# A change to a kernel

A Trainium2 kernel in raw Bass. Each change is traced through the code before it is run; then its result is given, and at the end why.

## The inputs

From the reference program:

~~~python
D_MODEL = 1024
BATCH = 1
SEQ = 512
DEPTH = 2
CHUNK = 64
N_META = 16
N_A = DEPTH // 2
N_B = DEPTH - N_A
D_FF = 2816
POOL_WINDOWS = (2, 4, 8, 16)
N_POOL_GROUPS = len(POOL_WINDOWS)
POOL_GROUP = D_MODEL // N_POOL_GROUPS
N_HEADS = 8
QK_NOPE = 64
QK_ROPE = 32
V_HEAD = 64
KV_RANK = 256
Q_RANK = 384
ROPE_THETA = 10000.0
Q_BLOCK = 128
EPS = 1e-6
DEPTH_2 = 1
HEAD_DIM = 64
W_ATTN = N_HEADS * HEAD_DIM
C_CONF = D_MODEL // 2
CONF_WIDTH = 31
C_SC = D_MODEL // 2
SC_WIDTH = 3
N_BRANCH = 3
D_FF_2 = ((8 * D_MODEL + 2) // 3 + 255) // 256 * 256
BLOCK_Q = 128
SPLIT_SIZES = (W_ATTN, W_ATTN, W_ATTN, C_CONF, C_CONF, C_SC, C_SC, C_SC, N_BRANCH * D_MODEL)
SPLIT_IDX = tuple(int(i) for i in np.cumsum(SPLIT_SIZES)[:-1])
N_IN = int(sum(SPLIT_SIZES))
_drawn_inputs = setup_inputs
def setup_inputs(seed=0):
    out = dict(first_inputs(seed))
    for name, value in second_inputs(seed + 1).items():
        if name != "x":
            out[name + "_2"] = value
    return out
def setup_inputs(seed=0):
    import zlib
    import numpy as np
    out = dict(_drawn_inputs(seed))
    spreads = {}
    factors = {'kv_in_norm': 3.573,
     'kv_latent_norm': 3.584,
     'q_latent_norm': 4.994,
     'q_norm_g_2': 7.58,
     'k_norm_g_2': 7.648,
     'conf_dw_b_2': 5.107,
     'conf_ln_g_2': 3.375,
     'conf_ln_b_2': 8.0,
     'gate_b_2': 8.0}
    for name, (base, spread) in spreads.items():
        noise = np.random.default_rng([zlib.crc32(name.encode()), seed]).standard_normal(out[name].shape)
        drawn = base * np.exp(spread * noise) if base else spread * noise
        out[name] = __import__('jax').numpy.asarray(drawn.astype(out[name].dtype))
    for name, factor in factors.items():
        out[name] = (out[name] * factor).astype(out[name].dtype)
    return out
~~~

## The kernel

This version passes the check below. Parts that the changes do not touch are left out, as marked.

~~~python
# ... lines 1 to 3 stand in the diff
from concourse import mybir
F32 = mybir.dt.float32
F32R = mybir.dt.float32r
ALU = mybir.AluOpType
ACT = mybir.ActivationFunctionType
AX_X = mybir.AxisListType.X
P = 128
D = 1024
KD = D // P
SEQ = 512
NT = SEQ // P
NMETA = 16
T1 = SEQ + NMETA
HALF = T1 // 2
CUT = SEQ // 2
XROW = {T1: 272, SEQ: SEQ // 2}
FF = 2816
PAIRS = (2, 3, 3, 3)
FMAX = 2 * max(PAIRS)
KP = KD // 2
NH, DN, DR, DV = 8, 64, 32, 64
# ... lines 25 to 32 left out
CW = 512
CT = CW // P
CONV, SCW = 31, 3
BRANCHES = (0, 2, 1)
RING = 5
# ... lines 38 to 43 stand in the diff
TURN = (3, 1, 2, 0)
POOL_W = (2, 4, 8, 16)
C_ID, C_NTRI, C_NONE, C_ONE, C_HEAD, C_MASK = (i * P for i in range(6))
C_MAIN = 6 * P
BAND = 2 * P
# ... lines 49 to 70 left out
    def at(self, eng, name):
        return self.value[eng, name] if self.known else 1
# ... lines 73 to 85 left out
    def __init__(self, stage, j, raw=None, add=None):
        self.stage, self.j, self.raw, self.add = stage, j, raw, add
def units():
# ... lines 89 to 93 left out
    def ffn(f):
        for part, pairs in enumerate(PAIRS):
            st = f"gu{f}{part}"
            for it in range(pairs):
                base, order = len(out), turns(part, it)
# ... lines 99 to 126 left out
U0 = {}
# ... lines 128 to 162 left out
LAST_BANKS = {("T", NH - 1, 2): 4, ("T", NH - 1, 3): 5, ("V", NH - 2, 0): 0}
PT_ROW, PT_HEAD = 3 * P, 13 * P
WO_AHEAD = 3
def mla_order():
    steps = [(h, i) for h in range(NH) for i in range(NT)]
    queries = {(0, 0): 2, (0, 1): 3, (1, 1): 4, (2, 1): 5, (3, 1): 6, (4, 1): 7}
    order = [("Q", 0, 0), ("Q", 1, 0)]
    for n, (hd, i) in enumerate(steps):
# ... lines 171 to 179 left out
        if i == 0 and hd >= 3 and hd % 2:
            order.append(("V", hd - 3, 0))
        if (hd, i) in queries:
            order.append(("Q", queries[hd, i], 0))
    last = NH - 1
    return order + [("p", last, 3), ("T", last, 1), ("W", 0, 0), ("T", last, 2),
                    ("T", last, 3), ("high", last, 0), ("W", 1, 0), ("V", last - 1, 0), ("o", last - 1, 0), ("W", 2, 0)]
# ... lines 187 to 197 stand in the diff
def program(nc, w, out, C):
    C.start()
    at = C.at
    ctx = ExitStack()
    with ctx:
# ... lines 203 to 206 left out
        def place(name, shape, dt=F32, at=None):
            size = int(np.prod(shape[1:])) * 4
            size = (size + 31) // 32 * 32
            if at is None:
                at = top[0]
                top[0] += size
                assert top[0] <= limit, (name, top[0], limit)
            return nc.alloc_sbuf_tensor_at(name, list(shape), dt, offset=at)
# ... lines 215 to 231 left out
        spH_at = top[0]
# ... lines 233 to 244 left out
        zs = zone(KD * SEQ * 4)
# ... lines 246 to 266 left out
        za = zx
# ... lines 268 to 290 left out
        prob = place("prob", [P, 4, T1], F32, z1 + 4 * T1 * 4)
        hbw = CONV - 1 + SEQ
        scw = SCW - 1 + SEQ
        zk = za + 2 * CT * SEQ * 4
        zc = zk + 2 * CT * SEQ * 4
# ... lines 296 to 311 stand in the diff
        hscale = place("hscale", [P, SEQ], F32R, z1 + 5 * T1 * 4)
        maskR = place("maskR", [P, 2, P], F32R, zs + (NT * CW + SEQ + tri[NT]) * 4)
        assert NT * CW + SEQ + tri[NT] + 2 * P <= KD * SEQ
        conv = place("conv", [P, CT, SEQ], F32, zc)
        hcr = place("hcr", [P, CT, SEQ], F32, zc + CT * SEQ * 4)
        q2 = place("q2", [P, CT, SEQ], F32, zk)
        k2 = place("k2", [P, CT, SEQ], F32, zk + CT * SEQ * 4)
        o2 = q2
        o2L = place("o2L", [P, CT, SEQ], F32R, zk)
        o2H = place("o2H", [P, CT, SEQ], F32R, zk + CT * SEQ * 4)
# ... lines 322 to 330 left out
        mgL = place("mgL", [P, KD - 2, SEQ], F32R, zc)
        mgL2 = place("mgL2", [P, 2, SEQ], F32R, zx + KD * SEQ * 8 + xbytes[SEQ])
        def merged_low(d):
            return mgL[:, d, :] if d < KD - 2 else mgL2[:, d - KD + 2, :]
        zt = place("zt", [P, NT + 1, D], F32, zx + 2 * xbytes[T1])
        bands = place("bands", [P, len(POOL_W), BAND], F32, zx + 2 * xbytes[T1] + FMAX * T1 * 8)
        zout = [(t, min(t + ZSTEP, T1)) for t in range(0, T1, ZSTEP)]
# ... lines 338 to 349 stand in the diff
        none_ = cst[:, C_NONE:C_NONE + P]
        ones = cst[:, C_ONE:C_ONE + P]
        hsum = cst[:, C_HEAD:C_HEAD + P]
        mask = cst[:, C_MASK:C_MASK + P]
        def pairs(ap):
# ... lines 355 to 361 stand in the diff
            at = hd % 3 * PT_HEAD + j * PT_ROW
            return pT[:, at + j * P:at + SEQ]
        def pt_column(hd, i):
            at = hd % 3 * PT_HEAD + i * P
            return pT[:, at:at + (i + 1) * PT_ROW].rearrange("p (j q) -> p j q", j=i + 1)[:, :, 0:P]
# ... lines 367 to 370 left out
        def flat(s):
            return ps[:, 2 * s:2 * s + 2, :].rearrange("p c n -> p (c n)")
        def f32(ap):
            return ap.bitcast(F32)
# ... lines 375 to 384 left out
        pe_done = sem("pe_done")
        dve_done = sem("dve_done")
        act_done = sem("act_done")
# ... lines 388 to 406 left out
        def _(sp):
            def load_x(k):
                sp.dma_start(h[:, k:k + 2, :], w["tokens"][:, k:k + 2, :]).then_inc(s_x[k // 2], 16)
            def load(src):
                r = next_load[0]
                next_load[0] += 1
                if r >= RAW:
                    for u in USERS[r - RAW]:
                        if UNITS[u].raw is None:
                            sp.wait_ge(dve_done, at("dve", f"sum:{u}"))
                        else:
                            sp.wait_ge(h_done, u + 1)
                            if u in BY_DVE:
                                sp.wait_ge(dve_done, at("dve", f"low:{u}"))
                            else:
                                sp.wait_ge(lo_in[u % RING], 16 * SLOT_ADDS[u])
# ... lines 423 to 428 left out
            def load_ffn(f):
                gate, up, down = ffn_weights(f)
                row = 0
                for part, n in enumerate(PAIRS):
                    for it in range(n):
                        c = (row + 2 * it) * P
                        pieces = (((gate, 0), (gate, 1), (up, 0), (up, 1)) if part == it == 0 else
                                  ((gate, 0), (up, 0), (up, 1), (gate, 1)))
                        for i, (wt, e) in enumerate(pieces):
                            load(kpart(wt, e * KP, KP, c, c + 2 * P))
                            if f == part == it == 0 and i < 3:
# ... lines 440 to 442 left out
                                else:
                                    sp.dma_start(cst[:, :], w["consts"]).then_inc(s_c, 16)
# ... lines 445 to 448 left out
            sp.dma_start(gains[:, :], w["gains"]).then_inc(s_g, 16)
            load_ffn(0)
            sp.dma_start(bands[:, :, :], w["bands"]).then_inc(s_b, 16)
# ... lines 452 to 456 left out
            sp.wait_ge(dve_done, at("dve", f"up:gu1{len(PAIRS) - 1}:{PAIRS[-1] - 1}"))
            sp.dma_start(tab[:, :, :], w["tables"]).then_inc(s_t, 16)
# ... lines 459 to 472 left out
            for e in range(4):
                load_pair(SEC["qk"[e // 2]] + 2 * (e % 2) * P)
                if e == 1:
                    sp.wait_ge(dve_done, at("dve", f"up:gu3{len(PAIRS) - 1}:{PAIRS[-1] - 1}"))
                    sp.dma_start(heads[0:HROWS, :], w["heads"]).then_inc(s_h, 16)
# ... lines 478 to 494 left out
            for k in range(KD - 1):
                sp.wait_ge(dve_done, at("dve", f"h:f4out:{k}"))
                sp.dma_start(out[k], x2[:, k, :]).then_inc(s_out, 16)
            for c, name in enumerate(("h:f4out:half", f"h:f4out:{KD - 1}")):
                half = slice(c * SEQ // 2, (c + 1) * SEQ // 2)
                sp.wait_ge(dve_done, at("dve", name))
                sp.dma_start(out[KD - 1][:, half], x2[:, KD - 1, half]).then_inc(s_out, 16)
            sp.wait_ge(s_out, 16 * (KD + 1))
        @block.gpsimd
        def _(pool):
            given = [0]
            def lows(upto):
                while given[0] < min(upto, NUNITS):
                    u = given[0]
                    given[0] += 1
                    if UNITS[u].raw is None or u in BY_DVE:
                        continue
                    pool.wait_ge(n_done, ADDS[u])
                    nc.gpsimd.dma_start(wL[:, u % RING, :], raw[:, UNITS[u].raw % RAW, :],
                                        accum_op=ALU.add).then_inc(lo_in[u % RING], 16)
# ... lines 515 to 521 stand in the diff
                C.tick("pe", name)
            def free(s):
                if owner[s]:
                    eng, ev = owner[s]
                    pe.wait_ge({"dve": dve_done, "act": act_done}[eng], at(eng, ev))
            def ahead(n):
                return TURN[(count[0] + n) % SLOTS]
            def group(name, reader=None, s=None):
                if s is None:
                    s = ahead(0)
                    count[0] += 1
                free(s)
                owner[s] = reader or ("dve", "rd:" + name)
                C.slot[name] = s
                return s
            def product(s, T, wcol, sl, rhs, start, stop):
                aH_, aL_ = rhs
                parts = [(0, CUT), (CUT, T1)] if T == T1 else [(0, T)]
                wh, wl = wH[:, sl, wcol:wcol + P], wL[:, sl, wcol:wcol + P]
# ... lines 541 to 547 stand in the diff
            def weights(u):
                if UNITS[u].raw is None or u in BY_DVE:
                    pe.wait_ge(dve_done, at("dve", f"low:{u}"))
                else:
                    pe.wait_ge(h_done, u + 1)
# ... lines 553 to 562 left out
            def stats(name, s, src, lhs, ev):
                pe.wait_ge(dve_done, at("dve", ev))
                for n, ap in enumerate(src):
                    T = ap.shape[1]
                    cuts = [(0, CUT), (CUT, T1)] if T == T1 else [(0, T)]
                    for c, (a, b) in enumerate(cuts):
                        to = CUT if T == T1 and c == 0 else 0
                        ins = nc.tensor.matmul(ps[:, 2 * s + c, to:to + b - a], lhs, ap[:, a:b],
                                               start=n == 0, stop=n == len(src) - 1,
                                               skip_group_check=True)
# ... lines 573 to 582 left out
            def first_iteration(f):
# ... lines 584 to 598 left out
                for p, only in runs:
# ... lines 600 to 603 left out
                    for j, k in ([(j, k) for k in range(KP) for j in range(2)] if p == "g1" else
# ... lines 605 to 607 left out
                        if what == "g" and j == 0:
                            pe.wait_ge(dve_done, at("dve", f"xp:f{f}:{4 * e + k}"))
# ... lines 610 to 612 left out
                        for q, (lhs, x) in enumerate(((wh, bH), (wh, bL), (wl, bH))):
                            for half in range(2):
                                ins = nc.tensor.matmul(ps[:, 2 * s + half, 0:TH], lhs, x[:, b + half, k, :],
                                                       start=e == k == q == 0,
                                                       stop=e == 1 and k == KP - 1 and q == 2,
                                                       skip_group_check=True)
# ... lines 619 to 622 left out
            def ffn(f):
# ... lines 624 to 628 left out
                for part, n in enumerate(PAIRS):
                    st = f"gu{f}{part}"
                    for it in range(n):
# ... lines 632 to 637 left out
                        for i, p in enumerate(turns(part, it)):
# ... lines 639 to 645 left out
                            elif p == 6:
                                s = x
                                pe.wait_ge(act_done, at("act", f"{st}:{it}:c1"))
                            elif p == 3:
                                s = y
                                pe.wait_ge(act_done, at("act", f"{st}:{it}:c5"))
# ... lines 652 to 816 left out
            def clear(b):
                if readers[b]:
                    eng, ev = readers[b]
                    pe.wait_ge({"dve": dve_done, "act": act_done}[eng], at(eng, ev))
# ... lines 821 to 843 left out
            for what, hd, i in mla_order():
# ... lines 845 to 848 left out
                if what == "Q":
# ... lines 850 to 852 left out
                    b0, _ = banks(f"uq:{hd}", ("dve", f"rd:uq:{hd}"))
                    for k in range(KQ):
                        if hd == 0:
                            pe.wait_ge(dve_done, at("dve", f"rd:dq:{k}"))
# ... lines 857 to 863 left out
                if what == "W":
                    if hd == 0:
                        pe.wait_ge(dve_done, at("dve", f"ol{NH - 4}"))
# ... lines 867 to 870 left out
                if what == "S":
                    b0, b1 = banks(name, ("act", f"mla:e{hd}:{i}"), 2 if w > BANK else 1)
                    if i == 0:
                        pe.wait_ge(act_done, at("act", f"kcat{hd}"))
                        pe.wait_ge(dve_done, at("dve", f"qcat{hd}"))
# ... lines 876 to 880 left out
                elif what == "T":
                    pe.wait_ge(dve_done, at("dve", f"mla:p{hd}:{i}"))
                    b0, _ = banks(name, ("act", f"mla:t{hd}:{i}"), 1, LAST_BANKS.get((what, hd, i)))
# ... lines 884 to 890 left out
                else:
                    pe.wait_ge(act_done, at("act", f"mla:t{hd + 1}:{NT - 1}"))
                    b0, _ = banks(name, ("dve", f"ol{hd}"), 1, LAST_BANKS.get((what, hd, i)))
                    for j in range(NT):
                        for e in range(2):
                            rows, cols = slice(e * DV, (e + 1) * DV), slice((hd + e) * DV, (hd + e + 1) * DV)
                            nc.tensor.matmul(b0[rows, j * P:], vreal[:, j, cols], pt_row(hd + e, j),
                                             start=j == 0, stop=False, skip_group_check=True)
                    pe.wait_ge(act_done, at("act", f"mla:h{hd + 1}"))
                    for e in range(2):
                        rows, cols = slice(e * DV, (e + 1) * DV), slice((hd + e) * DV, (hd + e + 1) * DV)
                        ins = nc.tensor.matmul(b0[rows, :], vmeta[:, cols], pmT[:, e, :],
                                               start=False, stop=True, skip_group_check=True)
                done(ins, name)
            pe.wait_ge(dve_done, at("dve", f"ol{NH - 2}"))
            for d in range(KD):
                if d >= WO_AHEAD:
                    group(f"wo:{d}", None, TURN[d % SLOTS])
                else:
                    owner[TURN[d]] = "dve", f"rd:wo:{d}"
# ... lines 911 to 919 stand in the diff
                for k in ks:
                    if kwait and f == 0:
                        pe.wait_ge(dve_done, at("dve", f"xl:{kwait}:{4 * e + k}"))
                    ins = product(s, SEQ, k * 2 * P + f * P, (u + e) % RING, xs(4 * e + k),
                                  e == 0 and k == 0, e == 1 and k == 3)
                if 3 not in ks:
                    return
                if e == 1:
                    done(ins, f"{stage}:{2 * n + f}")
                elif f == 1:
                    done(ins, f"{stage}:u{u}")
            def mpair(u, stage, n, kwait=None, stats_of=None):
                for e in range(2):
                    if e and stats_of is not None:
                        head_stats(stats_of)
                    for ks in ((range(3), [3]) if kwait and e else (range(4),)):
                        for f in range(2):
                            quarter(u, stage, n, e, f, kwait, ks)
            def head_stats(n):
                for f in range(2 * n, 2 * n + 2):
                    pe.wait_ge(dve_done, at("dve", f"sql:qk:{f}"))
                    for e, part in enumerate((sqH, sqL)):
                        ins = nc.tensor.matmul(ps[0:2 * NH, 1, :], maskR[:, 0, f * 2 * NH:(f + 1) * 2 * NH],
                                               part[:, f % 2, :], start=f == e == 0, stop=f == NH - 1 and e == 1,
                                               skip_group_check=True)
                    done(ins, f"st:qk:{f}")
            def head_scales(a, b):
                for f in range(a, b):
                    pe.wait_ge(dve_done, at("dve", "hr" if f < 3 else f"qkn{f - 3}"))
                    done(nc.tensor.matmul(ps[:, f % 3 * 2 + 3, :], headsR[0:HROWS, f * P:(f + 1) * P],
                                          hscale[0:HROWS, :], start=True, stop=True), f"hr:{f}")
            for n in range(4):
# ... lines 952 to 956 left out
                if n == 2:
                    s = group("rcol")
                    for t in range(NT):
                        ins = nc.tensor.matmul(ps[:, 2 * s, t:t + 1], rs[0:1, t * P:(t + 1) * P],
                                               ones[0:1, 0:1], start=t == 0, stop=t == NT - 1,
                                               skip_group_check=True)
# ... lines 963 to 965 left out
            for j in range(4):
                weights(U0["v"] + j)
                for t in range(NT):
# ... lines 969 to 975 left out
                    if j == 3:
                        done(ins, f"v:{t}")
                if j < 3:
                    done(ins, f"v:u{j}")
                if j == 0:
                    head_stats(3)
                if j == 1:
# ... lines 983 to 1018 stand in the diff
                elif what == "r":
                    sums(*at_)
                elif what == "o":
# ... lines 1022 to 1028 stand in the diff
                for p in range(4):
                    u = U0["br"] + (turn * 4 + p) * 3
                    mpair(u, f"gate{b}", p)
                    weights(u + 2)
                    for e in range(2):
                        s = group(f"y{b}:{2 * p + e}")
                        for k in range(CT):
                            if p == 0 and e == 0:
                                pe.wait_ge(dve_done, at("dve", f"{ready[b]}{k}"))
# ... lines 1038 to 1046 left out
            for p in range(4):
                u = U0["wo2"] + 2 * p
                sl = [group(f"wo2:{2 * p}"), group(f"wo2:{2 * p + 1}")]
                for e in range(2):
                    weights(u + e)
                    for f in range(2):
                        for k in range(4):
                            if p == 0 and f == 0:
                                pe.wait_ge(dve_done, at("dve", f"mgl{4 * e + k}"))
# ... lines 1056 to 1063 left out
        def _(act):
            def fn(ins, *names):
                ins.then_inc(act_done, 1)
                C.tick("act", *names)
            def on_dve(name):
                act.wait_ge(dve_done, at("dve", name))
            def on_pe(name):
                act.wait_ge(pe_done, at("pe", name))
            made, negated = [0], set()
            def negative(u, name=None):
# ... lines 1074 to 1080 left out
                nc.scalar.activation(wL[:, s, :], raw[:, r % RAW, :], ACT.Copy, scale=-1.0).then_inc(n_done, 1)
            def high(u, name=None):
# ... lines 1083 to 1089 left out
                if r is None:
                    on_dve(f"sum:{u}")
                    nc.scalar.activation(wH[:, s, :], wS[:, s, :], ACT.Copy).then_inc(h_done, 1)
# ... lines 1093 to 1095 left out
                nc.scalar.activation(wH[:, s, :], raw[:, r % RAW, :], ACT.Copy).then_inc(h_done, 1)
            def after(stage, j, name):
# ... lines 1098 to 1100 left out
            def prep(p, k, gain, T, squares=True):
# ... lines 1102 to 1106 left out
                if gain:
                    fn(nc.scalar.activation((xH0 if T == T1 else xH)[:, k, 0:T], src(p, k), ACT.Copy,
                                            scale=gcol(*gain, k)), f"xh:{p}:{k}")
            def rows(f, k):
# ... lines 1111 to 1115 left out
            def plain_block(f, k, gain):
                b = XI[(1, 2)[k // KP]]
                fn(nc.scalar.activation(blocks[f][0][:, b:b + 2, k % KP, :], rows(f, k), ACT.Copy,
                                        scale=gcol(*gain, k)), f"xph:f{f}:{k}")
            def scaled_block(f, k, gain):
                fn(nc.scalar.activation(u12s[f][:, k, :], rows(f, KP + k)[:, 1, :], ACT.Copy,
                                        scale=gcol(*gain, KP + k)), f"u:f{f}:{k}")
            def block5(f, k, gain):
                on_dve(f"d5:f{f}:{k}")
                fn(nc.scalar.activation(blocks[f][0][:, XI[5], k, :], d5s[f][:, k, :], ACT.Copy,
                                        scale=gcol(*gain, k)), f"x5h:f{f}:{k}")
            def block6(f, k):
                on_dve(f"t6:f{f}:{k}")
                fn(nc.scalar.activation(blocks[f][0][:, XI[6], k, :], sixes[f][:, k, :], ACT.Copy,
                                        scale=-1.0), f"x6h:f{f}:{k}")
            def block47(f, n):
                for k in range(KP):
                    on_dve(f"t{n}:f{f}:{k}")
                    fn(nc.scalar.activation(blocks[f][0][:, XI[n], k, :], mixes[f][:, k, :], ACT.Copy,
                                            scale=-1.0), f"x{n}h:f{f}:{k}")
# ... lines 1136 to 1326 left out
            for k in range(KKV):
                on_dve("ss:dkv:7")
                act.wait_ge(act_done, at("act", f"clat{k}"))
# ... lines 1330 to 1336 left out
            for k in range(KQ):
# ... lines 1338 to 1340 left out
                fn(nc.scalar.activation(cqH[:, k, 0:SEQ], slot(f"dq:{k}", SEQ), ACT.Copy,
                                        scale=gcol("q_latent_norm", k)), f"cqh:{k}")
# ... lines 1343 to 1355 left out
            def exponential(hd, i):
# ... lines 1357 to 1359 left out
                fn(nc.scalar.activation(t2[:, st, 0:w], scores(hd, i), ACT.Exp,
                                        bias=small[:, 4 * st:4 * st + 1],
                                        accum_out=small[:, 4 * st + 1:4 * st + 2]), f"mla:e{hd}:{i}")
            waiting = None
            for what, hd, i in mla_order() + [("end", 0, 0)]:
                s = C.slot.get(f"mla:{what}{hd}:{i}", 0)
                if waiting and what in ("S", "Q", "V", "end"):
# ... lines 1367 to 1400 left out
            for n in range(4):
# ... lines 1402 to 1407 left out
                for f in (2 * n, 2 * n + 1):
# ... lines 1409 to 1416 left out
                        on_pe(f"st:qk:{f - 2}")
                    fn(nc.scalar.activation(sq[:, f % 2, 0:SEQ], (q2, k2)[f // 4][:, f % 4, :], ACT.Square))
                    fn(nc.scalar.activation(sqH[:, f % 2, :], (q2, k2)[f // 4][:, f % 4, :], ACT.Square),
                       f"sq:qk:{f}")
            on_dve("var:qk")
# ... lines 1422 to 1467 stand in the diff
                        fn(nc.scalar.activation(m[:, x % 2, 0:SEQ], t2[:, x % 2, 0:SEQ], ACT.Sigmoid), f"sig:cf:{x}")
                    behind = None
                if what in ("cf", "sc"):
                    n, e, f = at_
                    if f == 1:
# ... lines 1473 to 1478 stand in the diff
                        on_dve(f"cm:{c}")
                        if c >= 2:
                            on_dve(f"ss:ln:{c - 2}")
                        fn(nc.scalar.activation(sq[:, c % 2, 0:SEQ], conv[:, c, :], ACT.Square), f"sq:ln:{c}")
                elif p == 2:
                    on_dve("rd:st:lnv")
                    fn(nc.scalar.activation(sd[:, 0:SEQ], var[:, 0:SEQ], ACT.Abs_reciprocal_sqrt), "sd:ln")
                elif p == 3:
                    for c in range(CT):
                        on_dve(f"ln:{c}")
                        fn(nc.scalar.activation(hbn[:, c % 2, 0:SEQ], lnt[:, c % 2, 0:SEQ], ACT.Silu,
                                                bias=gcol("conf_ln_b_2", c), scale=gcol("conf_ln_g_2", c)),
                           f"hbn{c}")
                        act.wait_ge(act_done, at("act", f"hbn{c}"))
                        fn(nc.scalar.activation(hbH[:, c, :], hbn[:, c % 2, 0:SEQ], ACT.Copy), f"hbh{c}")
            for turn, b in enumerate(BRANCHES):
                for p in range(4):
# ... lines 1496 to 1498 left out
                    for e in range(2):
                        d = 2 * p + e
                        on_dve(f"rd:gate{b}:{d}")
                        fn(nc.scalar.activation(t2[:, e, 0:SEQ], t1[:, e, 0:SEQ], ACT.Sigmoid,
                                                bias=gcol("gate_b_2", b * KD + d)), f"sig{b}:{d}")
# ... lines 1504 to 1525 left out
        def _(dve):
            V = nc.vector
            def do(ins, *names):
                ins.then_inc(dve_done, 1)
                C.tick("dve", *names)
            def own(name=None):
                dve.wait_ge(dve_done, at("dve", name) if name else C.here("dve"))
            def on_act(name):
                dve.wait_ge(act_done, at("act", name))
            def on_pe(name):
                dve.wait_ge(pe_done, at("pe", name))
# ... lines 1537 to 1549 left out
            def sums(u, name=None):
                if u >= NUNITS or UNITS[u].raw is not None:
                    return
                if name:
                    on_pe(name)
                a, b = UNITS[u].add
                for what, i in (a, b):
                    if what == "raw":
                        dve.wait_ge(raw_in[i % RAW], landed(i))
                    else:
                        own(f"sum:{i}")
                a, b = (raw[:, i % RAW, :] if what == "raw" else wS[:, i % RING, :] for what, i in (a, b))
                do(V.tensor_tensor(wS[:, u % RING, :], a, b, ALU.add), f"sum:{u}")
# ... lines 1563 to 1573 left out
            def after(stage, j, name):
                sums(U0[stage] + j + RING, name)
                lows(U0[stage] + j + RING)
            def rows(f, k):
# ... lines 1578 to 1961 left out
            def query(hd):
                on_pe(f"uq:{hd}")
                do(V.tensor_tensor(qcat[:, hd, 0:SEQ], ps[:, C.slot.get(f"uq:{hd}", 0), :], ss[:, 0:SEQ], ALU.mult),
                   f"rd:uq:{hd}", f"qcat{hd}")
# ... lines 1966 to 1969 left out
            order = mla_order()
# ... lines 1971 to 2051 left out
            hrows = slice(0, 2 * NH)
            on_pe(f"st:qk:{NH - 1}")
            do(V.tensor_scalar(var[hrows, 0:SEQ], ps[hrows, 1, :], 1.0 / DV, EPS, ALU.mult, ALU.add), "var:qk")
            rsqrt(rl[hrows, 0:SEQ], var[hrows, 0:SEQ], sd[hrows, 0:SEQ], "sd:qk")
            own()
            do(V.tensor_copy(hscale[hrows, :], rl[hrows, 0:SEQ]))
            own()
# ... lines 2059 to 2065 stand in the diff
                    t = (q2, k2)[f // 4][:, f % 4, :]
                    do(V.scalar_tensor_tensor(t, t, gcol(("q_norm_g_2", "k_norm_g_2")[f // 4], 0),
                                              ps[:, f % 3 * 2 + 3, :], ALU.mult, ALU.mult), f"qkn{f}")
            own()
            do(V.tensor_tensor(rs2[:, 0:SEQ], rs[:, 0:SEQ], rs[:, 0:SEQ], ALU.mult))
            head_norm(0, 6)
            C.also("dve", "qz0")
# ... lines 2073 to 2105 left out
            def sc(n):
# ... lines 2107 to 2119 left out
                if part == 1:
                    for tap in range(SCW):
                        for e in range(2):
# ... lines 2123 to 2126 left out
                            else:
                                do(V.scalar_tensor_tensor(m[:, e, 0:SEQ], xc[:, e, tap:tap + SEQ], wt,
                                                          m[:, e, 0:SEQ], ALU.mult, ALU.add))
                        own()
                elif part == 2:
                    for e in range(2):
# ... lines 2133 to 2165 stand in the diff
                if behind:
                    if behind[0] == "cf" and behind[1] % 2:
# ... lines 2168 to 2180 stand in the diff
                            wait_taps = 0
                    else:
# ... lines 2183 to 2188 stand in the diff
                    for c in range(CT):
                        do(V.scalar_tensor_tensor(conv[:, c, :], slot("st:mean", SEQ), -1.0 / CW, conv[:, c, :],
                                                  ALU.mult, ALU.add),
                           *([f"cm:{c}"] + (["rd:st:mean"] if c == CT - 1 else [])))
                    for c in range(CT):
                        add_square("ln", c, SEQ)
                elif p == 2:
# ... lines 2196 to 2292 left out
def _layout(inputs):
    a = {n: np.ascontiguousarray(v) for n, v in inputs.items()}
    gains = []
    for n, (_, k) in GAIN.items():
        v = a.pop(n).reshape(-1)
        gains.append(np.tile(v, k * P // v.size).reshape(k, P).T)
# ... lines 2299 to 2303 left out
    head = np.concatenate([np.arange(DN), DN + rope, DN + half])
# ... lines 2305 to 2322 left out
~~~

## The check

Each version is built for the chip and then run in the instruction-level simulator with its race detector on. The run must end, and the outputs must be finite and agree with the reference within bounds. A version can fail by a data race, a semaphore race, a deadlock, NaN or inf, wrong values, a read of memory that it has not written, or a refusal by the build. The simulator fills memory that was never written with NaN and refuses most reads of bytes that still belong to an earlier tile.

## Change 1, to the kernel above

~~~diff
--- before.py
+++ after.py
@@ -1,3 +1,4 @@
+import itertools
 from contextlib import ExitStack
 import numpy as np
 import concourse.bass as bass
@@ -38,6 +39,7 @@
 RAW = 6
 UW = 1024
 SLOTS = 4
+BESIDE = (0, 2, 2.5)
 WARM = 13
 BANK = 512
 NEG = -1.0e30
@@ -187,11 +189,11 @@
 def blend_order():
     quarters = [(st, n, e, f) for st, pairs in (("cf", 4), ("sc", 6)) for n in range(pairs)
                 for e in range(2) for f in range(2)]
-    after = {"z": 3, "r": 1, "o": 1}
-    order = [quarters.pop(0)]
-    for hd in range(NH):
+    after = {"z": 6, "r": 2, "o": 2}
+    order = [quarters.pop(0), quarters.pop(0)]
+    for pair in range(NH // 2):
         for what, n in after.items():
-            order.append((what, hd))
+            order.append((what, pair))
             order += quarters[:n]
             del quarters[:n]
     return order + quarters
@@ -296,16 +298,19 @@
         hb = place("hb", [P, CT, hbw], F32, za + (2 * CT * SEQ - CT * hbw) * 4)
         xc = place("xc", [P, 2, scw], F32, z1 + 6 * T1 * 4)
         tri = [sum(SEQ - i * P for i in range(j)) for j in range(NT + 1)]
-        spls = place("spls", [P, tri[NT]], F32, za)
-        splL = place("splL", [P, tri[NT]], F32R, za)
-        splH = place("splH", [P, tri[NT]], F32R, spH_at)
-        sumR = place("sumR", [P, 2, P], F32R, spH_at + tri[NT] * 4)
-        assert tri[NT] + 2 * P <= 3 * T1
-        assert CT * hbw + tri[NT] <= 2 * CT * SEQ
+        own_at = {"AB": zs + NT * CW * 4, "E": zs + (NT * CW + 2 * SEQ) * 4, "CD": spH_at}
+        high_at = {"AB": za, "E": za + 2 * SEQ * 4, "CD": zc + (CT + 2) * SEQ * 4}
+        width = {x: SEQ if x == "E" else 2 * SEQ for x in own_at}
+        spls = {x: place(f"spl{x}", [P, width[x]], F32, at) for x, at in own_at.items()}
+        splL = {x: place(f"splL{x}", [P, width[x]], F32R, at) for x, at in own_at.items()}
+        splH = {x: place(f"splH{x}", [P, width[x]], F32R, at) for x, at in high_at.items()}
+        attns = {x: place(f"attn{x}", [P, width[x]], F32, at) for x, at in high_at.items()}
+        sumR = place("sumR", [P, 2, P], F32R, spH_at + 2 * SEQ * 4)
+        assert 2 * SEQ + 2 * P <= 3 * T1
+        assert CT * hbw + 3 * SEQ <= 2 * CT * SEQ
+        assert 3 * SEQ <= SEQ + tri[NT]
         assert CT * SEQ <= 2 * CT * SEQ - 2 * hbw
         v2 = place("v2", [P, NT, CW], F32, zs)
-        qpad = place("qpad", [P, SEQ], F32, zs + NT * CW * 4)
-        attns = place("attns", [P, tri[NT]], F32, zs + (NT * CW + SEQ) * 4)
         heads = place("heads", [P, 2 * NH * DV], F32, zs + (NT * CW + SEQ) * 4)
         headsR = place("headsR", [P, 2 * NH * DV], F32R, zs + (NT * CW + SEQ) * 4)
         sqH, sqL = (place(n, [P, 2, SEQ], F32R, a) for n, a in (("sqH", z1), ("sqL", z1 + 2 * T1 * 4)))
@@ -338,12 +343,19 @@
         ztok = [slice(a, a + P) for a in (max(0, min(t - POOL_W[-1], T1 - P)) for t, _ in zout)]
         assert len(ztok) == NT + 1
         pvar, psd, prs = (small[:, 16 + i * NH:16 + i * NH + NT + 1] for i in range(3))
-        def spl(j):
-            return spls[:, tri[j]:tri[j + 1]]
-        def spl_parts(j):
-            return [t[:, tri[j]:tri[j + 1]] for t in (splH, splL)]
-        def attn(j):
-            return attns[:, tri[j]:tri[j + 1]]
+        pieces = ("CD", "E", "AB")
+        bank_of = {"AB": 6, "CD": 2, "E": 1}
+        def place_of(e, j):
+            n = SEQ - j * P
+            return {0: "AB", 1: "CD", 2: "E", 3: "CD"}[j], {0: e * SEQ, 1: e * SEQ, 2: e * 2 * P, 3: e * SEQ + 3 * P}[j], n
+        def cut(tiles, e, j):
+            x, a, n = place_of(e, j)
+            return tiles[x][:, a:a + n]
+        def whole(x):
+            return ps[:, bank_of[x]:bank_of[x] + width[x] // SEQ, :].rearrange("p b n -> p (b n)")
+        def z_of(e, j):
+            x, a, n = place_of(e, j)
+            return ps[:, bank_of[x] + a // SEQ, a % SEQ:a % SEQ + n]
         ps = ctx.enter_context(nc.psum_tensor("ps", [P, 2 * SLOTS, BANK], F32))
         ident = cst[:, C_ID:C_ID + P]
         ntri = cst[:, C_NTRI:C_NTRI + P]
@@ -355,7 +367,7 @@
             return ap.rearrange("p (c n) -> p c n", c=2)
         def slot(name, T):
             s = C.slot.get(name, 0)
-            return flat(s)[:, CUT:CUT + T] if T == T1 else ps[:, 2 * s, 0:T]
+            return flat(s)[:, CUT:CUT + T] if T == T1 else ps[:, int(2 * s), 0:T]
         def halves(s, T):
             return ps[:, 2 * s:2 * s + 2, 0:T // 2]
         def pt_row(hd, j):
@@ -515,7 +527,7 @@
             lows(NUNITS)
         @block.tensor
         def _(pe):
-            owner = [None] * SLOTS
+            owner = {s: None for s in (*range(SLOTS), *BESIDE)}
             count = [0]
             def done(ins, name):
                 ins.then_inc(pe_done, 1)
@@ -541,7 +553,7 @@
                 for n, (lhs, r) in enumerate(((wh, aH_), (wh, aL_), (wl, aH_))):
                     for c, (a, b) in enumerate(parts):
                         to = CUT if T == T1 and c == 0 else 0
-                        ins = nc.tensor.matmul(ps[:, 2 * s + c, to:to + b - a], lhs, r[:, a:b],
+                        ins = nc.tensor.matmul(ps[:, int(2 * s) + c, to:to + b - a], lhs, r[:, a:b],
                                                start=start and n == 0, stop=stop and n == 2,
                                                skip_group_check=True)
                 return ins
@@ -911,9 +923,9 @@
                 done(wo_part(d, range(NH // 2 - 1 if d < WO_AHEAD else 0, NH // 2)), f"wo:{d}")
             count[0] = 0
             ffn(3)
-            def quarter(u, stage, n, e, f, kwait=None, ks=range(4)):
+            def quarter(u, stage, n, e, f, kwait=None, ks=range(4), s=None):
                 if e == 0:
-                    group(f"{stage}:{2 * n + f}")
+                    group(f"{stage}:{2 * n + f}", None, s)
                 if f == 0:
                     weights(u + e)
                 s = C.slot[f"{stage}:{2 * n + f}"]
@@ -983,36 +995,65 @@
                     pe.wait_ge(act_done, at("act", "heads"))
                 if j:
                     head_scales(3 * j - 3, min(3 * j, NH))
-            def logits(hd):
-                pe.wait_ge(act_done, at("act", f"qpad{hd}"))
-                if hd == 0:
+            def logits(p):
+                if p == 0:
+                    pe.wait_ge(act_done, at("act", "masks"))
                     pe.wait_ge(dve_done, at("dve", f"qkn{NH - 1}"))
-                if hd:
-                    pe.wait_ge(dve_done, at("dve", f"rd:o2:{hd - 1}"))
-                for j in reversed(range(NT)):
-                    b = ps[:, 2 * j + 1, :]
-                    n = SEQ - j * P
-                    nc.tensor.matmul(b[:, 0:n], k2[:, hd // 2, j * P:(j + 1) * P], qpad[:, j * P:],
-                                     start=True, stop=False, skip_group_check=True)
-                    done(nc.tensor.matmul(b[:, 0:P], maskR[:, 0, :], maskR[:, 1, :], start=False, stop=False,
-                                          skip_group_check=True), f"z{hd}:{j}")
-            def sums(hd):
-                for j in reversed(range(NT)):
-                    b = ps[:, 2 * j + 1, :]
-                    pe.wait_ge(dve_done, at("dve", f"spl{hd}:{j}"))
-                    for i in range(j, NT):
-                        for e, t in enumerate(spl_parts(i)):
-                            ins = nc.tensor.matmul(b[:, (i - j) * P:SEQ - j * P], sumR[:, int(i > j), :], t,
-                                                   start=False, stop=i == NT - 1 and e == 1,
-                                                   skip_group_check=True)
-                    done(ins, f"r{hd}:{j}")
-            def values(hd):
-                b = ps[:, 2 * NT - 1, :]
-                for j in reversed(range(NT)):
-                    pe.wait_ge(act_done, at("act", f"a{hd}:{j}"))
-                    ins = nc.tensor.matmul(b[:, j * P:], v2[:, j, hd // 2 * P:(hd // 2 + 1) * P], attn(j),
-                                           start=j == NT - 1, stop=j == 0, skip_group_check=True)
-                done(ins, f"o2:{hd}")
+                    pe.wait_ge(dve_done, at("dve", f"rd:v:{NT - 1}"))
+                else:
+                    pe.wait_ge(dve_done, at("dve", f"rd:o2:{p - 1}"))
+                opens = ((0, 2), (1, 3), (0, 1), (0, 0), (1, 0))
+                for e, j in ((0, 2), (1, 3), (0, 1), (1, 1), (0, 3), (1, 2), (0, 0), (1, 0)):
+                    rows = slice(e * DV, (e + 1) * DV)
+                    if (e, j) == (1, 2):
+                        pe.wait_ge(pe_done, at("pe", f"z{p}:02"))
+                    ins = nc.tensor.matmul(z_of(e, j), k2[rows, p, j * P:(j + 1) * P], q2[rows, p, j * P:],
+                                           start=(e, j) in opens, stop=False, skip_group_check=True)
+                    if (e, j) == (0, 2):
+                        done(ins, f"z{p}:02")
+                twice = maskR[:, 1:2, :].broadcast_to([P, 2, P])
+                for c in range(2):
+                    both = ps[:, bank_of["CD"] + c, :].rearrange("p (a b) -> p a b", a=4)[:, 0:4:3, :]
+                    ins = nc.tensor.matmul(both, maskR[:, 0, :], twice, start=False, stop=False, skip_group_check=True)
+                done(ins, f"z{p}:CD")
+                done(nc.tensor.matmul(pairs(ps[:, bank_of["E"], :])[:, :, 0:P], maskR[:, 0, :], twice,
+                                      start=False, stop=False, skip_group_check=True), f"z{p}:E")
+                for e in range(2):
+                    ins = nc.tensor.matmul(z_of(e, 0)[:, 0:P], maskR[:, 0, :], maskR[:, 1, :],
+                                           start=False, stop=False, skip_group_check=True)
+                done(ins, f"z{p}:AB")
+            def sums(p):
+                def add(out, later, of, last=False):
+                    for t, tiles in enumerate((splH, splL)):
+                        ins = nc.tensor.matmul(out, sumR[:, later, :], of(tiles), start=False, stop=last and t == 1,
+                                               skip_group_check=True)
+                    return ins
+                def one(e, j, i):
+                    return add(z_of(e, j)[:, (i - j) * P:], int(i > j), lambda tiles: cut(tiles, e, i), i == NT - 1)
+                pe.wait_ge(dve_done, at("dve", f"spl{p}:CD"))
+                for e in range(2):
+                    one(e, 3, 3)
+                pe.wait_ge(dve_done, at("dve", f"spl{p}:E"))
+                add(ps[:, bank_of["E"], :], 0, lambda tiles: tiles["E"][:, :])
+                add(pairs(ps[:, bank_of["E"], :])[:, :, P:], 1, lambda tiles: pairs(tiles["CD"][:, :])[:, :, 3 * P:], True)
+                for e in range(2):
+                    for i in range(1, NT):
+                        one(e, 1, i)
+                pe.wait_ge(dve_done, at("dve", f"spl{p}:AB"))
+                for e in range(2):
+                    for i in range(NT):
+                        ins = one(e, 0, i)
+                done(ins, f"r{p}")
+            def values(p):
+                for x, js in (("CD", (3, 1)), ("E", (2,)), ("AB", (0,))):
+                    pe.wait_ge(act_done, at("act", f"a{p}:{x}"))
+                    for j in js:
+                        for e in range(2):
+                            rows, head = slice(e * DV, (e + 1) * DV), slice((2 * p + e) * DV, (2 * p + e + 1) * DV)
+                            ins = nc.tensor.matmul(ps[rows, bank_of["E"], j * P:], v2[:, j, head], cut(attns, e, j),
+                                                   start=j == NT - 1, stop=j == 0, skip_group_check=True)
+                done(ins, f"o2:{p}")
+            taken = itertools.cycle(BESIDE)
             for what, *at_ in blend_order():
                 if what == "z":
                     logits(*at_)
@@ -1022,7 +1063,7 @@
                     values(*at_)
                 else:
                     n, e, f = at_
-                    quarter(U0[what] + 2 * n, what, n, e, f)
+                    quarter(U0[what] + 2 * n, what, n, e, f, s=None if e else next(taken))
             inner = ((o2H, o2L), (hbH, hbL), (hcH, hcL))
             ready = ("o2l", "hbl", "hcl")
             for turn, b in enumerate(BRANCHES):
@@ -1422,46 +1463,43 @@
             fn(nc.scalar.activation(sd[0:2 * NH, 0:SEQ], var[0:2 * NH, 0:SEQ], ACT.Abs_reciprocal_sqrt), "sd:qk")
             for j in range(4):
                 after("v", j, f"v:u{j}" if j < 3 else "v:3")
-            def query(hd):
-                on_dve(f"qz{hd}")
-                if hd == 0:
-                    fn(nc.scalar.activation(maskR[:, 0, :], ident, ACT.Copy))
-                    fn(nc.scalar.activation(maskR[:, 1, :], mask, ACT.Copy))
-                    fn(nc.scalar.activation(sumR[:, 0, :], ntri, ACT.Copy))
-                    fn(nc.scalar.activation(sumR[:, 1, :], none_, ACT.Copy))
-                r = slice(hd % 2 * DV, hd % 2 * DV + DV)
-                fn(nc.scalar.activation(qpad[r, :], q2[r, hd // 2, :], ACT.Copy), f"qpad{hd}")
-            def softplus(hd):
-                for j in reversed(range(NT)):
-                    on_pe(f"z{hd}:{j}")
-                    fn(nc.scalar.activation(spl(j), ps[:, 2 * j + 1, 0:SEQ - j * P], ACT.Abs), f"abs{hd}:{j}")
-                for j in reversed(range(NT)):
-                    act.wait_ge(act_done, at("act", f"abs{hd}:{j}"))
-                    fn(nc.scalar.activation(spl(j), spl(j), ACT.Exp, scale=-1.0), f"exp{hd}:{j}")
-                for j in reversed(range(NT)):
-                    act.wait_ge(act_done, at("act", f"exp{hd}:{j}"))
-                    fn(nc.scalar.activation(spl(j), spl(j), ACT.Ln, bias=ones[:, 0:1]), f"ln{hd}:{j}")
-                for j in reversed(range(NT)):
-                    on_dve(f"sp{hd}:{j}")
-                    fn(nc.scalar.activation(spl_parts(j)[0], spl(j), ACT.Copy), f"sph{hd}:{j}")
-            query(0)
+            def masks():
+                on_dve("qz0")
+                fn(nc.scalar.activation(maskR[:, 0, :], ident, ACT.Copy))
+                fn(nc.scalar.activation(maskR[:, 1, :], mask, ACT.Copy))
+                fn(nc.scalar.activation(sumR[:, 0, :], ntri, ACT.Copy))
+                fn(nc.scalar.activation(sumR[:, 1, :], none_, ACT.Copy), "masks")
+            def softplus(p):
+                for x in pieces:
+                    on_pe(f"z{p}:{x}")
+                    fn(nc.scalar.activation(spls[x][:, :], whole(x), ACT.Abs), f"abs{p}:{x}")
+                for x in pieces:
+                    act.wait_ge(act_done, at("act", f"abs{p}:{x}"))
+                    fn(nc.scalar.activation(spls[x][:, :], spls[x][:, :], ACT.Exp, scale=-1.0), f"exp{p}:{x}")
+                for x in pieces:
+                    act.wait_ge(act_done, at("act", f"exp{p}:{x}"))
+                    fn(nc.scalar.activation(spls[x][:, :], spls[x][:, :], ACT.Ln, bias=ones[:, 0:1]), f"ln{p}:{x}")
+            def softplus_high(p):
+                for x in pieces:
+                    on_dve(f"sp{p}:{x}")
+                    fn(nc.scalar.activation(splH[x][:, :], spls[x][:, :], ACT.Copy), f"sph{p}:{x}")
+            masks()
+            pair = since_z = 0
+            started = False
             behind = None
             order = blend_order() + [("end",)]
             for (what, *at_), (following, *_) in zip(order, order[1:] + [("end",)]):
                 if what == "z":
-                    softplus(*at_)
+                    pair, = at_
+                    since_z, started = 0, True
+                    softplus(pair)
                 elif what == "r":
-                    hd, = at_
-                    for j in reversed(range(NT)):
-                        on_pe(f"r{hd}:{j}")
-                        fn(nc.scalar.activation(attn(j), ps[:, 2 * j + 1, 0:SEQ - j * P], ACT.Exp), f"a{hd}:{j}")
+                    on_pe(f"r{pair}")
+                    for x in ("E", "CD", "AB"):
+                        fn(nc.scalar.activation(attns[x][:, :], whole(x), ACT.Exp), f"a{pair}:{x}")
                 elif what == "o":
-                    hd, = at_
-                    if hd + 1 < NH:
-                        query(hd + 1)
-                    if hd % 2:
-                        on_dve(f"rd:o2:{hd}")
-                        fn(nc.scalar.activation(o2H[:, hd // 2, :], o2[:, hd // 2, :], ACT.Copy), f"o2h{hd // 2}")
+                    on_dve(f"rd:o2:{pair}")
+                    fn(nc.scalar.activation(o2H[:, pair, :], o2[:, pair, :], ACT.Copy), f"o2h{pair}")
                 if behind is not None and following != "r":
                     for x in (behind, behind + 1):
                         on_dve(f"rd:cf:{x}")
@@ -1473,6 +1511,9 @@
                         after(what, 2 * n + e, f"{what}:{2 * n + 1}" if e else f"{what}:u{U0[what] + 2 * n}")
                     if what == "cf" and n % 2 and e == f == 1:
                         behind = 2 * n
+                    since_z += 1
+                    if since_z == 3 and started:
+                        softplus_high(pair)
             def layer_norm(p):
                 if p == 1:
                     for c in range(CT):
@@ -2059,7 +2100,6 @@
             do(V.tensor_tensor(hscale[4 * NH:HROWS, :], rl[hrows, 0:SEQ], f32(hscale[hrows, :]), ALU.subtract), "hr")
             do(V.memset(hb[:, :, 0:CONV - 1], 0.0))
             do(V.memset(xc[:, :, 0:SCW - 1], 0.0))
-            do(V.memset(qpad[DV:P, :], 0.0))
             def head_norm(a, b):
                 for f in range(a, b):
                     on_pe(f"hr:{f}")
@@ -2133,33 +2173,19 @@
                         do(V.tensor_tensor(hcr[:, 2 * p + e, :], t1[:, e, 0:SEQ], m[:, e, 0:SEQ], ALU.mult),
                            f"hcr{2 * p + e}")
             ahead = {"z": 2, "r": 4, "o": 4}
-            since = "z"
+            since = "o"
             behind = None
             gates = None
-            hd = 0
+            pair = since_z = wait_taps = 0
             order = blend_order() + [("end",)]
-            head = wait_taps = 0
-            for (what, *at_), (following, *coming) in zip(order, order[1:] + [("end",)]):
+            for (what, *at_), (following, *_) in zip(order, order[1:] + [("end",)]):
                 since = what if what in ahead else since
-                if following == "r":
-                    head, = coming
-                    for j in reversed(range(NT)):
-                        on_act(f"ln{head}:{j}")
-                        do(V.scalar_tensor_tensor(spl(j), ps[:, 2 * j + 1, 0:SEQ - j * P], 0.0, spl(j),
-                                                  ALU.max, ALU.add), f"sp{head}:{j}")
-                    for j in reversed(range(NT)):
-                        on_act(f"sph{head}:{j}")
-                        high_, low_ = spl_parts(j)
-                        do(V.tensor_tensor(low_, spl(j), f32(high_), ALU.subtract), f"spl{head}:{j}")
-                if what == "r":
-                    hd, = at_
+                if what == "z":
+                    pair, = at_
+                    since_z = 0
                 elif what == "o":
-                    hd, = at_
-                    r = slice(hd % 2 * DV, hd % 2 * DV + DV)
-                    on_pe(f"o2:{hd}")
-                    do(V.tensor_copy(o2[r, hd // 2, :], ps[r, 2 * NT - 1, :]), f"rd:o2:{hd}")
-                    if hd + 1 < NH:
-                        do(V.memset(qpad[r, :], 0.0), f"qz{hd + 1}")
+                    on_pe(f"o2:{pair}")
+                    do(V.tensor_copy(o2[:, pair, :], ps[:, bank_of["E"], :]), f"rd:o2:{pair}")
                 if gates is not None and what == ("o" if gates == 1 else "r"):
                     gated(gates)
                     gates = None
@@ -2168,13 +2194,13 @@
                         gates = behind[1]
                     (cf if behind[0] == "cf" else sc)(behind[1])
                     behind = None
-                if what == "z" and hd % 2 == 0 and hd or what == "end":
-                    c = hd // 2 - 1 if what == "z" else CT - 1
+                if what == "z" and pair or what == "end":
+                    c = pair - 1 if what == "z" else CT - 1
                     on_act(f"o2h{c}")
                     do(V.tensor_tensor(o2L[:, c, :], o2[:, c, :], f32(o2H[:, c, :]), ALU.subtract), f"o2l{c}")
                 if what in ("cf", "sc"):
                     n, e, f = at_
-                    if since == "z" and hd == NH - 2:
+                    if since == "z" and pair == NH // 2 - 1:
                         wait_taps += ahead[since]
                         if following == "r":
                             taps(wait_taps)
@@ -2183,6 +2209,17 @@
                         taps(ahead[since])
                     if e == f == 1:
                         behind = (what, n)
+                    since_z += 1
+                    if since_z == 2 and since == "z":
+                        for x in pieces:
+                            on_act(f"ln{pair}:{x}")
+                            do(V.scalar_tensor_tensor(spls[x][:, :], whole(x), 0.0, spls[x][:, :], ALU.max, ALU.add),
+                               f"sp{pair}:{x}")
+                    elif since_z == 4 and since == "z":
+                        for x in pieces:
+                            on_act(f"sph{pair}:{x}")
+                            do(V.tensor_tensor(splL[x][:, :], spls[x][:, :], f32(splH[x][:, :]), ALU.subtract),
+                               f"spl{pair}:{x}")
             def layer_norm(p):
                 if p == 1:
                     on_pe("st:mean")
~~~

### Trace

1. Hunks, in order.
 - `BESIDE = (0, 2, 2.5)`: half-slots, giving PSUM banks 0, 4 and 5.
 - `blend_order`: four head pairs, with 6/2/2 quarters after z/r/o and two quarters first.
 - Placement: `spls`/`splL` at `own_at`, `splH`/`attns` at `high_at`; `sumR` moves; `qpad` goes.
 - Helpers: `place_of`, `cut`, `whole`, `z_of` over banks 6-7 (AB), 2-3 (CD) and 1 (E).
 - `slot` and `product` take `int(2 * s)`; `owner` becomes a dict; `quarter` takes `s`.
 - `logits`, `sums` and `values` work per pair, with new semaphore names.
 - ScalarE: `masks`, `softplus`, `softplus_high`, exponentials, `o2H`.
 - VectorE: the `qpad` memset goes; `sp`, `spl` and `rd:o2` work per pair.

2. Order by hand. There are 16 cf and 24 sc quarters, numbered 0 to 39. The sequence is 0,1,z0,2-7,r0,8,9,o0,10,11,z1,12-17,r1,18,19,o1,20,21,z2,22-27,r2,28,29,o2,30,31,z3,32-37,r3,38,39,o3,end. Each z has six quarters before its r, so the VectorE triggers at `since_z == 2` and `4` and the ScalarE trigger at `3` each fire once per pair. The two quarters before z0 fire nothing: `since = "o"` on VectorE, `started = False` on ScalarE.

3. Do the layouts fill their banks? Bank 2 (e=0) holds j=1 in columns 0-383 and j=3 in 384-511; bank 3 does the same for e=1. Bank 1 holds j=2 twice, 256 columns each. Banks 6 and 7 hold j=0. Every column that `whole(x)` reads is written, so the wide reads meet no unwritten word.

4. Do the start flags destroy a neighbour? `opens` gives one start per bank: (0,2) bank 1, (1,3) bank 3, (0,1) bank 2, (0,0) bank 6, (1,0) bank 7. The partners (1,2), (1,1) and (0,3) follow without start, and their cleared bits make them overwrite. The Trainium skill's PSUM page sanctions exactly this for disjoint columns. Masks and sums then accumulate.

5. Row tiles: e=0 takes partitions 0-63 and e=1 takes 64-127. The PSUM page warns that writes from different row tiles into one bank collide. Bank 2 has only e=0, bank 3 only e=1, bank 6 only e=0, bank 7 only e=1. Bank 1 has both, and before (1,2) stands `pe.wait_ge(pe_done, at("pe", f"z{p}:02"))`, incremented by `done(ins, f"z{p}:02")` on (0,2) itself. Masks use all 128 rows, so they share rows with either tile. The collision closes on that wait.

6. Mask and sum views. `a=4`, `0:4:3` selects columns 0-127 and 384-511: the diagonals of j=1 and j=3. In `sums`, E takes 512 columns of splE, then `pairs(...)[:, :, P:]` takes CD columns 384-511 of each half, which is i=3 into j=2 at offset 128. For e=0, j=1, i=2, the output has 384-128 = 256 columns and `cut` yields 256. For j=0, i=3, both have 128. Shapes agree. Both operands are F32R, while k2 with q2 and v2 with attns are F32 on both sides.

7. `values` writes bank 1, where E logits lay. Order j = 3,1,2,0. Start at j=3 clears the bank on the two quadrants of each e; j=1 adds on 384-511 and overwrites 128-383; j=2 adds on 256-511; j=0 adds on 128-511 and overwrites 0-127. Could it overwrite E before ScalarE reads it? ScalarE goes E, CD, AB, and PE first waits on `a{p}:CD`, whose count stands after E on a FIFO engine. Different e are column tiles, which may share a bank.

8. Reuse of banks by z. For p=0, `qkn7` covers banks 3, 5 and 7 (head scales) and bank 1 (statistics, read earlier by VectorE), while `rd:v:3` covers the v slots. For later p, `rd:o2:{p-1}` covers bank 1, and PE had already waited for `a{p-1}:AB`, covering 2, 3, 6 and 7.

9. Quarters: `taken` advances at e=0 only, giving banks 0, 4, 5, 0, 4, 5. Bank 5 has `owner[2.5] = None` at first; its first use is quarter 4, after z0, where PE waited for `qkn7`. Group 3 (quarter 5) reuses bank 0 and waits on `rd:cf:0`; VectorE reads that in the item of quarter 4. The readers inside `cf` and `sc` are left out; `slot` now yields an integer bank. Gate groups afterwards use banks 0, 2, 4 and 6, with owners 0 and 2 current.

10. Deadlock. VectorE at quarter 3 waits `ln0`, which needs only z0. ScalarE at quarter 4 waits `sp0`. VectorE at quarter 5 waits `sph0`, with no need of PE quarter 5. PE r0 waits `spl0:*`. `gated(1)` at o0 waits sigmoids that ScalarE issues in item r0; `gated(3)` at r1 waits those of quarter 16. No cycle appears.

11. SBUF, in floats. High AB at za 0-1023, E at 1024-1535; hb begins at 4096-2168 = 1928. Own AB at zs+2048-3071, E at 3072-3583, below maskR at 3840. These cross `headsR` (2560-3583), last read by the head scales before `qkn7`, and ScalarE writes only after z. `sumR` at spH+1024-1279 clears own CD (0-1023). `masks` waits `qz0`, behind the statistics on maskR and the VectorE work on that region.

12. High CD at zc+3072-4095 equals hcr blocks 2 and 3. Does `sc` write them during a pair? The print shows `hcr[:, 2 * p + e, :]` at part 2; with six sc pairs the second such write would be n=5. `behind` is set at quarter 39 and processed in item o3, after `on_pe("o2:3")` and the copy. All reads of attn CD are done. Earlier tenants of that region are left out in part.

13. Tile handover. splH and attns share bytes: attns is written after `r{p}`, when PE has read splH, and the next splH follows sp, ln, z and `rd:o2`. splL overlays spls exactly, after `sph`. `o2[:, p, :]` overwrites q2 of pair p after its logits; `o2H` overwrites k2 of pair p after `rd:o2:p`; `o2l` at the next z waits `o2h`. Removing the `qpad` chain removes no wait needed here, since `masks` carries the constants.

14. Weighing. No printed line yields a fault. The riskiest access is the second row tile in bank 1, closed by the `z{p}:02` wait; next is high CD over hcr, closed by `on_pe` of o2:3. Residual risk lies in left-out placements and readers. The forecast is a pass.

Verdict before the run: it passes the check (chance of passing: 82 in 100).

### Result

The version passed the check. It also gave the right result on a Trainium2 chip.

## Why change 1 passed

A near version failed with a data race:

~~~text
PsumBankConflict: PSUM bank conflict (core 0): PE WRITE(ps) and the earlier PE WRITE(ps) both use PSUM bank 1, partitions 0-31, and nothing orders them: the earlier instruction is PE instruction #11857 and engine PE is only synchronized with PE instructions through #11830. PSUM collision: two Tensor Engine matmuls from different row tiles (stationary operands at SBUF partitions 0 and 64, tiling mode 64x128) write the same PSUM bank quadrant (partitions 0-127 and 0-127) without ordering. The PE array runs different row tiles of one tiling mode concurrently; on trn2 this is NRT error 1004 (PSUM_COLLISION) at 4 or more fp32 columns per matmul and silently wrong sums at 1-2 columns.
[cut]
~~~

From that version to this one:

~~~diff
--- before.py
+++ after.py
@@ -1003,8 +1003,13 @@
                 else:
                     pe.wait_ge(dve_done, at("dve", f"rd:o2:{p - 1}"))
-                for e, j in ((0, 1), (1, 1), (0, 2), (1, 3), (0, 3), (1, 2), (0, 0), (1, 0)):
+                opens = ((0, 2), (1, 3), (0, 1), (0, 0), (1, 0))
+                for e, j in ((0, 2), (1, 3), (0, 1), (1, 1), (0, 3), (1, 2), (0, 0), (1, 0)):
                     rows = slice(e * DV, (e + 1) * DV)
-                    nc.tensor.matmul(z_of(e, j), k2[rows, p, j * P:(j + 1) * P], q2[rows, p, j * P:],
-                                     start=j < 2 or (e, j) == (0, 2), stop=False, skip_group_check=True)
+                    if (e, j) == (1, 2):
+                        pe.wait_ge(pe_done, at("pe", f"z{p}:02"))
+                    ins = nc.tensor.matmul(z_of(e, j), k2[rows, p, j * P:(j + 1) * P], q2[rows, p, j * P:],
+                                           start=(e, j) in opens, stop=False, skip_group_check=True)
+                    if (e, j) == (0, 2):
+                        done(ins, f"z{p}:02")
                 twice = maskR[:, 1:2, :].broadcast_to([P, 2, P])
                 for c in range(2):
~~~

The easiest break is PSUM bank 1. `place_of` puts j=2 of both heads of a pair there, at columns 0-255 and 256-511. The logits now take `k2[rows, p, ...]` with `rows` at partitions 0-63 or 64-127, so (0,2) and (1,2) are different row tiles writing one bank. The deciding rule, in the message and on the Trainium skill's PSUM page, is that row tiles of one tiling mode run concurrently and must not write one bank quadrant unordered. Disjoint columns do not help.

This version increments `pe_done` on (0,2) with `done(ins, f"z{p}:02")` and executes `pe.wait_ge(pe_done, at("pe", f"z{p}:02"))` before (1,2). Banks 2 and 6 receive only e=0 logits, banks 3 and 7 only e=1.

The near version had `(0, 2)` three places ahead of `(1, 2)`, with two matmuls between them and no wait. Its message names bank 1, stationary operands at partitions 0 and 64 and mode 64x128. The pair is (0,2) and (1,2), the only logits in that bank and, in the printed code, the only writes there whose stationary operands start at partitions 0 and 64 with 64 rows each. The fix also moved (0,2) to the front, so four matmuls lie between the two. `opens` moves bank 3's start from (1,1) to (1,3), still one start per bank.

The trace in hindsight. The forecast was right. Step 5 decided it: it found bank 1 as the only bank that takes logits of both heads, and closed it on the `z{p}:02` wait that the near version lacks.



Recounted and holding: the order with z3 at quarters 32-37, one start per bank, maskR at 3840, hb at 1928, high CD over hcr blocks 2 and 3.

Step 9 rested on left-out readers inside `cf` and `sc`. Step 12 guessed how `sc` splits n into parts. Steps 8 and 11 leaned partly on unprinted earlier tenants. The simulator's pass settles these doubts for its checks, and the chip run gave the right result.

To carry over. When a matmul's contraction is cut to 64 partitions so that two heads use different row tiles, list the PSUM bank of each output. Where both row tiles write one bank quadrant in one tiling mode, look for a wait that covers the first matmul's completion, or an explicit drain, before the second, even if columns are disjoint and both are on TensorE.
